# A change to a kernel

A Trainium2 kernel in Tile for eight cores. Each change is traced through the code before it is run; then its result is given, and at the end why.

## The inputs

From the reference program:

~~~python
D_MODEL = 1024
BATCH = 1
SEQ = 512
DEPTH = 2
GRID_W = 64
CTX_LEN = 256
N_DIFF_HEADS = 6
DIFF_HEAD_DIM = 64
DIFF_V_DIM = 2 * DIFF_HEAD_DIM
N_FOURIER_GROUPS = 4
FOURIER_GROUP_DIM = 64
ATTN_QK_W = N_DIFF_HEADS * 2 * DIFF_HEAD_DIM
ATTN_V_W = N_DIFF_HEADS * DIFF_V_DIM
FOURIER_W = N_FOURIER_GROUPS * FOURIER_GROUP_DIM
EVEN_IN_W = 2 * ATTN_QK_W + ATTN_V_W + FOURIER_W
EVEN_MIX_W = ATTN_V_W + FOURIER_W
CONV_K = 3
N_EXPERTS = 16
EC_CAPACITY_FACTOR = 2
D_EXPERT = 1024
ROPE_BASE = 10000.0
Q_BLOCK = 128
EPS = 1e-6
N_EVEN = (DEPTH + 1) // 2
N_ODD = DEPTH // 2
kernel_name = 'hybrid_diffattn_fourier_shortconv_ecmoe_dit'
_drawn_inputs = setup_float32
def setup_float32(seed: int = 0) -> dict:
    key = jax.random.key(0)
    ks = jax.random.split(key, 24)
    def nrm(k, shape, s):
        return jax.random.normal(k, shape, jnp.float32) * s
    D = D_MODEL
    return {
        'x': nrm(ks[0], (BATCH, SEQ, D), 1.0),
        'c': nrm(ks[1], (BATCH, D), 1.0),
        'ctx': nrm(ks[2], (BATCH, CTX_LEN, D), 1.0),
        'c_ctx': nrm(ks[3], (D,), 1.0),
        'ada_w': nrm(ks[4], (DEPTH, D, 6 * D), 0.5 * D ** -0.5),
        'ada_b': nrm(ks[5], (DEPTH, 6 * D), 0.02),
        'norm_mix': 1.0 + nrm(ks[6], (DEPTH, D), 0.02),
        'norm_ffn': 1.0 + nrm(ks[7], (DEPTH, D), 0.02),
        'attn_w_in': nrm(ks[8], (N_EVEN, D, EVEN_IN_W), D ** -0.5),
        'attn_q_norm': 1.0 + nrm(ks[9], (N_EVEN, DIFF_HEAD_DIM), 0.02),
        'attn_k_norm': 1.0 + nrm(ks[10], (N_EVEN, DIFF_HEAD_DIM), 0.02),
        'lam_q1': nrm(ks[11], (N_EVEN, DIFF_HEAD_DIM), 0.1),
        'lam_k1': nrm(ks[12], (N_EVEN, DIFF_HEAD_DIM), 0.1),
        'lam_q2': nrm(ks[13], (N_EVEN, DIFF_HEAD_DIM), 0.1),
        'lam_k2': nrm(ks[14], (N_EVEN, DIFF_HEAD_DIM), 0.1),
        'attn_subln': 1.0 + nrm(ks[15], (N_EVEN, DIFF_V_DIM), 0.02),
        'attn_w_out': nrm(ks[16], (N_EVEN, EVEN_MIX_W, D), EVEN_MIX_W ** -0.5),
        'conv_w_in': nrm(ks[17], (N_ODD, D, 3 * D), D ** -0.5),
        'conv_w': nrm(ks[18], (N_ODD, CONV_K, D), CONV_K ** -0.5),
        'conv_w_out': nrm(ks[19], (N_ODD, D, D), D ** -0.5),
        'router_w': nrm(ks[20], (DEPTH, D, N_EXPERTS), D ** -0.5),
        'moe_w_gate': nrm(ks[21], (DEPTH, N_EXPERTS, D, D_EXPERT), D ** -0.5),
        'moe_w_up': nrm(ks[22], (DEPTH, N_EXPERTS, D, D_EXPERT), D ** -0.5),
        'moe_w_down': nrm(ks[23], (DEPTH, N_EXPERTS, D_EXPERT, D), D_EXPERT ** -0.5),
    }
def setup_float32(seed=0):
    import zlib
    import numpy as np
    out = dict(_drawn_inputs(seed))
    spreads = {}
    factors = {'norm_mix': 4.19,
     'norm_ffn': 6.275,
     'attn_q_norm': 8.0,
     'attn_k_norm': 8.0,
     'lam_k1': 6.627,
     'lam_q2': 7.221,
     'lam_k2': 8.0,
     'attn_subln': 8.0}
    for name, (base, spread) in spreads.items():
        noise = np.random.default_rng([zlib.crc32(name.encode()), seed]).standard_normal(out[name].shape)
        drawn = base * np.exp(spread * noise) if base else spread * noise
        out[name] = __import__('jax').numpy.asarray(drawn.astype(out[name].dtype))
    for name, factor in factors.items():
        out[name] = (out[name] * factor).astype(out[name].dtype)
    return out
def setup_inputs():
    return {k: jnp.asarray(v).astype(jnp.bfloat16) for k, v in setup_float32(0).items()}
~~~

## The kernel

This version passes the check below. Parts that the changes do not touch are left out, as marked.

~~~python
import numpy as np
from concourse import mybir
import concourse.bass as bass
F = mybir.dt
ACT = mybir.ActivationFunctionType
ALU = mybir.AluOpType
AX = mybir.AxisListType
GROUPS = [list(range(8))]
EPS = 1e-6
def input_shard_spec():
    a = ("core_a", "core_b", "hbm")
    return {
        "moe_w_gate": (None, a, None, None),
        "moe_w_up": (None, a, None, None),
        "moe_w_down": (None, a, None, None),
        "ada_w": (None, None, a),
        "ada_b": (None, a),
        "conv_w": (None, None, a),
# ... lines 19 to 25 stand in the diff
    f = inv[d % 16]
    isrow = (d < 32).astype(np.float32)
    sign = np.where((p % 32) < 16, -1.0, 1.0).astype(np.float32)
    r8 = np.arange(8, dtype=np.float32)
    c64 = np.arange(64, dtype=np.float32)
    cr = np.cos(f[:, None] * r8) * isrow[:, None]
    cc = np.cos(f[:, None] * c64) * (1 - isrow)[:, None]
    sr = np.sin(f[:, None] * r8) * (isrow * sign)[:, None]
    sc = np.sin(f[:, None] * c64) * ((1 - isrow) * sign)[:, None]
# ... lines 35 to 41 stand in the diff
    dft = dft.reshape(4, 128, 1024).transpose(1, 0, 2)
    k = np.arange(64)
    a64 = 2 * np.pi * ((k[:, None] * k[None, :]) % 64) / 64
    t64 = np.zeros((8, 64, 64), np.float16)
    for r in range(8):
        j = (r % 2) * 32 + np.arange(32)
        t64[r, :, :32] = np.cos(a64[:, j])
        t64[r, :, 32:] = -np.sin(a64[:, j])
    tok = 4 * p[:, None] + np.arange(4)[None, :]
    oth = (4 * np.arange(128)[None, :] + np.arange(4)[:, None]).reshape(-1)
    import ml_dtypes
    tb = np.where(oth[None, None, :] < tok[:, :, None], -1e-37, 0.0).astype(ml_dtypes.bfloat16)
    return c32, np.ascontiguousarray(dft), t64, tb
def kernel(tc, ins, outs):
# ... lines 56 to 63 left out
    V, S, P, T, Q = nc.vector, nc.scalar, nc.gpsimd, nc.tensor, nc.sync
    pid = nc.partition_id()
    es = contextlib.ExitStack()
    with es:
        cp = es.enter_context(tc.sbuf_pool(name="cp", bufs=1))
        wp = es.enter_context(tc.sbuf_pool(name="wp", bufs=1))
        ps = es.enter_context(tc.psum_pool(name="ps", bufs=1))
        def big(shape, dt, name):
            return ps.tile(shape, dt, name=name, tag="big", bufs=3)
        last = {}
        def chained(q, inst):
            prev = last.get(q)
            if prev is not None:
                tc.add_manual_dep(inst.ins, prev, mybir.DependencyInfo(mybir.DependencyClass.NoSync, mybir.DependencyReason.DATA))
            last[q] = inst.ins.name
            return inst
        def ld(out, in_):
            return chained("q", Q.dma_start(out=out, in_=in_))
        def sml(shape, dt, name):
            return ps.tile(shape, dt, name=name, tag="sml", bufs=2)
        def exchange(jobs, shared):
            with tc.collective(replica_groups=GROUPS, shared_outs=[s[:] for s in shared], sems=len(jobs)) as cc:
                for sem, (o, i, kw, acq) in zip(cc.sems, jobs):
                    inc = cc.remote_dma_broadcast_einops(o, i, remote_sem=sem, **kw)
                    cc.wait_inc(sem, inc, acquire=[acq])
        def col(ap, shape):
            return ap.unsqueeze(2).to_broadcast(shape)
        c32 = cp.tile([128, NC32], F.float32, name="c32")
        rows = cp.tile([32, 128], F.bfloat16, name="rows")
        rows2 = cp.tile([32, 128], F.bfloat16, name="rows2")
        ident_b = cp.tile([128, 128], F.bfloat16, name="ident_b")
        ident_h = cp.tile([128, 128], F.float16, name="ident_h")
        adaw = cp.tile([128, 8, 768], F.bfloat16, name="adaw", tag="adaw")
        adab = cp.tile([1, 2, 768], F.bfloat16, name="adab")
        asrc = ins["ada_w"][0].rearrange("(k p) f -> p k f", p=128)
        ld(rows[0:8], ins["c"][0].rearrange("(k p) -> k p", p=128))
        chained("act0", S.dma_start(out=rows[8:16], in_=ins["c_ctx"][:].rearrange("(k p) -> k p", p=128)))
        for n in range(4):
            ld(adaw[:, 2 * n:2 * n + 2], asrc[:, 2 * n:2 * n + 2])
        chained("act0", S.dma_start(out=rows[16:32], in_=ins["norm_mix"][:].rearrange("l (k p) -> (l k) p", p=128)))
        chained("act0", S.dma_start(out=adab[:], in_=ins["ada_b"][:].unsqueeze(0)))
        S.preload_act_table_set("natural_log_exp_and_others")
        at = tc.sbuf_pool(name="attn", bufs=1)
        A = at.__enter__()
# ... lines 108 to 121 stand in the diff
        mskn, msks = c32[0:4, o0 + 210:o0 + 211], c32[0:4, o0 + 211:o0 + 212]
        V.memset(rows2[:], 0.0)
# ... lines 124 to 140 stand in the diff
        T.transpose(prm_ps[:, 0:32], rows[:], ident_b[0:32, 0:32])
        prm = cp.tile([128, 64], F.float32, name="prm")
        cvec, nmix, nffn = prm[:, 0:16], prm[:, 16:32], prm[:, 32:48]
        gq, gk, subl = prm[:, 48:49], prm[:, 49:50], prm[:, 50:51]
        cw = prm[:, 51:54]
        V.tensor_copy(prm[:, 0:32], prm_ps[:, 0:32])
        sl = cp.tile([128, 16], F.float32, name="sl")
        S.activation(sl[:], cvec, ACT.Exp, scale=-1.0)
# ... lines 149 to 159 left out
        def ada(l, wt, nv):
            ad = sml([128, 6, 2 * nv], F.float32, "ad")
            for k in range(8):
                for j in range(6):
                    T.matmul(ad[:, j], lhsT=wt[:, k, j * 128:(j + 1) * 128], rhs=cv[:, 0:2 * nv, k], start=(k == 0 and j == 0), stop=False, skip_group_check=True)
            for j in range(6):
                T.matmul(ad[:, j], lhsT=adab[0:1, l, j * 128:(j + 1) * 128], rhs=bsel[:, 0:2 * nv], start=False, stop=True, skip_group_check=True)
            adl = cp.tile([128, 6, nv], F.float32, name=f"adl{l}")
            V.tensor_reduce(adl[:], ad[:].rearrange("p j (v h) -> p j v h", h=2), op=ALU.add, axis=AX.X)
            al = cp.tile([128, 8, 6, nv], F.float32, name=f"adall{l}")
            exchange([(al[:], adl[:], dict(repeat="R p j v -> S p R j v"), al[:])], [al])
# ... lines 171 to 183 stand in the diff
        ld_win(2)
        ld(wf[:], wsrc[:, :, bass.ds((pid // 2) * 64 + 2304, 64)])
        ld(t64[:], t64_d[bass.ds(pid, 1)].rearrange("a p f -> (a p) f"))
        ld(rows2[18:19], ins["attn_subln"][:])
        ld(rows2[19:22], ins["conv_w"][0])
        for n, nm in enumerate(["lam_q1", "lam_q2", "lam_k1", "lam_k2"]):
            ld(lamv[:, n], ins[nm][:])
# ... lines 191 to 196 stand in the diff
            if qs[0] == 0:
                wts[l, nm, j] = pool.tile([128, 8, 1024], F.bfloat16, name=f"w{nm}{l}{j}", tag=f"{nm}{j}", bufs=1)
            w = wts[l, nm, j]
            src = ins[nm][l, j].rearrange("(k p) f -> p k f", p=128)
            if gate_src is not None:
                V.tensor_copy(w[0:1, 2 * qs[0], 0:1], gate_src)
            for q in qs:
                ld(w[:, 2 * q:2 * q + 2], src[:, 2 * q:2 * q + 2])
        load_moe(0, 0, WN[0], range(4), wp)
        load_moe(0, 0, WN[1], range(4), wp)
        wo = cp.tile([128, 8, 1024], F.bfloat16, name="wo", tag="wo")
        ld(wo[:, 0:6], ins["attn_w_out"][0, 0:768].rearrange("(k p) f -> p k f", p=128))
# ... lines 209 to 219 stand in the diff
        junk = A.tile([128, 1024], F.bfloat16, name="junk", tag="junk")
        xT = cp.tile([128, 8, 768], F.bfloat16, name="xT", tag="T2")
# ... lines 222 to 389 stand in the diff
        V.tensor_reduce(ls[:], lm[:], op=ALU.add, axis=AX.X)
        S.activation(ls[:], ls[:], ACT.Exp)
        V.tensor_sub(ls[:, 0:1], ls[:, 1:2], ls[:, 0:1])
        V.tensor_scalar_add(ls[:, 0:1], ls[:, 0:1], -0.2)
        lps = sml([128, 1], F.float32, "lps")
        T.matmul(lps[:], lhsT=onesr[:], rhs=ls[:, 0:1], start=True, stop=True)
        neglam = cp.tile([128, 1], F.float32, name="neglam")
        V.tensor_copy(neglam[:], lps[:])
        subl8 = cp.tile([128, 1], F.float32, name="subl8")
        V.tensor_scalar(subl8[:], subl, 0.8, None, op0=ALU.mult)
        oT = cp.tile([128, 512], F.float16, name="oT")
        yF = cp.tile([32, 512], F.float16, name="yF")
        t2_ = A.tile([128, 8, 768], F.float16, name="t2_", tag="T1")
# ... lines 403 to 407 left out
        def pe_scores(*tiles):
            for im in tiles:
                sps[im] = big([128, 1024], F.float32, "sp")
            for o, n in ((0, 512), (512, 256)):
                for x, (qi, ki) in enumerate(((0, 0), (1, 0), (0, 1))):
                    for i, m in tiles:
                        r = slice(m * 64, (m + 1) * 64)
                        chained("pe", T.matmul(sps[i, m][:, o:o + n], lhsT=qhl[r, qi, i * 128:(i + 1) * 128], rhs=khl[r, ki, o:o + n], start=(x == 0), stop=(x == 2)))
        def dve_max(i, m):
            if m == 0:
                sms[i, "nb"] = A.tile([128, 2], F.float32, name="nb", tag="nb", bufs=2)
                sms[i, "sm"] = A.tile([128, 2], F.float32, name="sm", tag="sm", bufs=2)
            nb = sms[i, "nb"]
            chained("dve", V.reduce_max(nb[:, m:m + 1], sps[i, m][:, 0:768], axis=AX.X))
            chained("dve", V.tensor_scalar(nb[:, m:m + 1], nb[:, m:m + 1], nrq[:, i, m:m + 1], None, op0=ALU.mult))
        def act_exp(i, m):
            chained("act", S.activation(a2v[(2 * i + m) % 4], sps[i, m][:, 0:768], ACT.Exp, scale=rq[:, i, m:m + 1],
                                        bias=sms[i, "nb"][:, m:m + 1], accum_out=sms[i, "sm"][:, m:m + 1]))
        def dve_dg(i):
            sm = sms[i, "sm"]
            chained("dve", V.reciprocal(sm[:], sm[:]))
            for m in range(2):
                d0 = (2 * i + m) % 4 * 128
                dgs[i, m] = t2_[:, 6, d0:d0 + 128]
                if m == 0:
                    chained("dve", V.tensor_scalar(dgs[i, m], ident_h[:], sm[:, 0:1], None, op0=ALU.mult))
                else:
                    chained("dve", V.tensor_scalar(dgs[i, m], ident_h[:], sm[:, 1:2], neglam[:], op0=ALU.mult, op1=ALU.mult))
        def pe_probs(i):
            for h in range(2):
                aps = apss[i, h] = sml([128, 3, 128], F.float32, "aps")
# ... lines 439 to 443 left out
        def act_cp(i):
            chained("act", S.copy(aTv(i)[:, 0:3], apss[i, 0][:]))
        def dve_cp(i):
            chained("dve", V.tensor_copy(aTv(i)[:, 3:6], apss[i, 1][:]))
        def pe_pv(i):
            home = sps[i + 2, 1] if i < 2 else big([128, 1024], F.float32, "oo")
            oos[i] = home[:, 768:1024].rearrange("p (a q) -> p a q", a=2)
            for kt in range(6):
                chained("pe", T.matmul(oos[i][:, 0], lhsT=v16[:, kt], rhs=aTv(i)[:, kt], start=(kt == 0), stop=(kt == 5)))
        def act_sq(i):
            osq = orrs[i, "q"] = A.tile([128, 128], F.float16, name="osq", tag="osq", bufs=2)
            chained("act", S.activation(osq[:], oos[i][:, 0], ACT.Square, scale=0.125))
        def pe_ss(i):
            chained("pe", T.matmul(oos[i][:, 1], lhsT=ones_h[:], rhs=orrs[i, "q"][:], start=True, stop=True))
        def act_rs(i):
            orr = orrs[i] = A.tile([128, 128], F.float32, name="orr", tag="orr", bufs=2)
            chained("act", S.activation(orr[:], oos[i][:, 1], ACT.Ln, scale=64.0 / 128, bias=epsc[:]))
            chained("act", S.activation(orr[:], orr[:], ACT.Exp, scale=-0.5))
        def dve_o(i):
            chained("dve", V.scalar_tensor_tensor(oT[:, i * 128:(i + 1) * 128], oos[i][:, 0], subl8[:], orrs[i][:], op0=ALU.mult, op1=ALU.mult))
        def fourier():
            fps = big([32, 512], F.float32, "fps")
            for i in range(4):
                for h in range(2):
                    chained("pe", T.matmul(fps[:], lhsT=z16[:, i, h * 32:(h + 1) * 32], rhs=dft[:, i, h * 512:(h + 1) * 512], start=(i == 0 and h == 0), stop=(i == 3 and h == 1)))
            chained("act", S.mul(yF[:], fps[:], float(1.0 / np.sqrt(512.0 * 64.0))))
        pe_scores((0, 0), (0, 1))
        pe_scores((1, 0))
# ... lines 472 to 479 stand in the diff
        for i in range(4):
            if i < 3:
                act_exp(i + 1, 0)
            dve_dg(i)
            if i < 2:
                pe_scores((i + 2, 0))
            if i > 0:
# ... lines 487 to 493 left out
                pe_scores((i + 2, 1))
                dve_max(i + 2, 0)
            act_cp(i)
            dve_cp(i)
            if i > 0:
                dve_o(i - 1)
            if i == 3:
# ... lines 501 to 506 stand in the diff
        tb = cp.tile([128, 4, 512], F.bfloat16, name="tb")
        ld(tb[:], tb_d[:])
        adaw1 = cp.tile([128, 8, 768], F.bfloat16, name="adaw1", tag="T2")
        asrc1 = ins["ada_w"][1].rearrange("(k p) f -> p k f", p=128)
        for n in range(2):
            ld(adaw1[:, 4 * n:4 * n + 4], asrc1[:, 4 * n:4 * n + 4])
        wc = cp.tile([128, 8, 384], F.bfloat16, name="wc", tag="T3")
        csrc = ins["conv_w_in"][0].rearrange("(k p) f -> p k f", p=128)
        for n in range(3):
            ld(wc[:, :, n * 128:(n + 1) * 128], csrc[:, :, bass.ds(pid * 128 + n * 1024, 128)])
        xoT = cp.tile([128, 8, 64], F.float32, name="xoT")
        tp = sml([128, 8, 64], F.bfloat16, "tpo")
        for k in range(8):
            T.transpose(tp[:, k], xo[:, k * 128:(k + 1) * 128], ident_b[0:64, 0:64])
        S.copy(xoT[:], tp[:])
        wr32 = cp.tile([128, 2, 8, 16], F.float32, name="wr32")
        V.tensor_copy(wr32[:], wrt[:])
        def router_prep(l, ad, nm):
            af = affine(ad, l, 3, 0, "af" + nm, nffn)
            aw = cp.tile([128, 8, 16], F.float32, name="aw" + nm)
            V.tensor_mul(aw[:], wr32[:, l], col(af[:], [128, 8, 16]))
            sp = sml([64, 16], F.float32, "shr")
            for m in range(8):
                T.matmul(sp[:], lhsT=chunk(ad, 3)[:, m:m + 1].to_broadcast([128, 64]), rhs=wr32[:, l, m], start=(m == 0), stop=(m == 7))
            sb = cp.tile([64, 16], F.float32, name="shrb" + nm)
            V.tensor_copy(sb[:], sp[:])
            return af, aw, sb
        rp0 = router_prep(0, ad0, "a")
        at.__exit__(None, None, None)
        B = es.enter_context(tc.sbuf_pool(name="late", bufs=1))
        oTr = cp.tile([128, 8, 64], F.float16, name="oTr")
        yFr = cp.tile([128, 2, 64], F.float16, name="yFr")
# ... lines 539 to 543 left out
        load_moe(0, 1, WN[2], range(4), B, oTr[0:1, 0, 0:1])
        def out_proj(w, rhs_k, gcol, xin, nm, order):
            x1 = cp.tile(B3, F.float32, name="x1" + nm)
            for h in range(2):
                yp = sml([128, 4, 64], F.float32, "yp" + nm)
# ... lines 549 to 552 left out
                for mm in range(4):
                    m = 4 * h + mm
                    V.scalar_tensor_tensor(x1[:, m], yp[:, mm], gcol[:, m:m + 1], xin[:, m], op0=ALU.mult, op1=ALU.add)
            return x1
        def moe(l, x1, rp, sh, gcol, nm, hooks):
            af, aw, shrb = rp
            sqs = B.tile(B3, F.bfloat16, name="nsq", tag="nsq", bufs=1)
            lgm = big([64, 32], F.float32, "lgm")
            lg, ms = lgm[:, 0:16], lgm[:, 16:17]
            htp = big([64, 1024], F.float32, "htp")
            for m in range(8):
                chained("act", S.activation(sqs[:, m], x1[:, m], ACT.Square))
                chained("pe", T.matmul(lg, lhsT=x1[:, m], rhs=aw[:, m], start=(m == 0), stop=(m == 7), skip_group_check=True))
                chained("pe", T.transpose(htp[:, m * 128:(m + 1) * 128], x1[:, m], ident))
            for m in range(8):
                chained("pe", T.matmul(ms, lhsT=sqs[:, m], rhs=mean_b[:, 0:1], start=False, stop=(m == 7), skip_group_check=True))
            r64 = B.tile([64, 1], F.float32, name="r64", tag="r64", bufs=1)
            chained("act", S.activation(r64[:], ms, ACT.Ln, bias=epsc[0:64]))
            chained("act", S.activation(r64[:], r64[:], ACT.Exp, scale=-0.5))
            lgs = B.tile([64, 16], F.float32, name="lgs", tag="lgs", bufs=1)
            chained("dve", V.scalar_tensor_tensor(lgs[:], lg, r64[:], shrb[:], op0=ALU.mult, op1=ALU.add))
            mx = B.tile([64, 1], F.float32, name="mx", tag="mx", bufs=1)
            chained("dve", V.tensor_reduce(mx[:], lgs[:], op=ALU.max, axis=AX.X, negate=True))
            aff = B.tile([64, 16], F.float32, name="aff", tag="aff", bufs=1)
            asum = B.tile([64, 1], F.float32, name="asum", tag="asum", bufs=1)
            chained("act", S.activation(aff[:], lgs[:], ACT.Exp, bias=mx[:], accum_out=asum[:]))
            hm = B.tile([64, 1024], F.float16, name="hm", tag="hm", bufs=1)
            chained("act", S.mul(hm[:, 512:1024], htp[:, 512:1024], r64[:]))
            chained("act", S.preload_act_table_set("silu_and_others"))
            chained("dve", V.reciprocal(asum[:], asum[:]))
            chained("dve", V.tensor_scalar(aff[:], aff[:], asum[:], None, op0=ALU.mult))
            chained("dve", V.tensor_scalar_mul(hm[:, 0:512], htp[:, 0:512], r64[:]))
            acol = B.tile([128, 4, 2], F.float32, name="acol", tag="acol", bufs=1)
            hall = B.tile([128, 4, 1024], F.float16, name="hall", tag="X1", bufs=1)
# ... lines 587 to 591 left out
            for j in range(2):
                ar = sml([128, 4, 128], F.float32, "ar")
                ars.append(ar)
                for i in range(4):
                    chained("pe", T.transpose(ar[:, i], acol[:, i, j:j + 1].to_broadcast([128, 128]), ident))
            rank = B.tile([128, 4, 2], F.float32, name="rank", tag="rank", bufs=1)
            cj = B.tile([128, 512], F.bfloat16, name="cj", tag="cj", bufs=1)
            sel = B.tile([128, 4, 2, 64], F.float16, name="sel", tag="sel", bufs=1)
            selg = B.tile([128, 4, 2, 64], F.float16, name="selg", tag="selg", bufs=1)
            xg = big([128, 8, 128], F.float32, "xg")
            for i in range(4):
                for j in range(2):
                    chained("dve", V.scalar_tensor_tensor(cj[:], ars[j][:].rearrange("p a q -> p (a q)"), acol[:, i, j:j + 1], tb[:, i],
                                                          op0=ALU.subtract, op1=ALU.is_gt, accum_out=rank[:, i, j:j + 1]))
                chained("dve", V.tensor_tensor(sel[:, i], iota.unsqueeze(1).to_broadcast([128, 2, 64]), col(rank[:, i], [128, 2, 64]), op=ALU.is_equal))
# ... lines 607 to 609 left out
            P.tensor_mul(selg[:].rearrange("p i j s -> p (i j) s"), sel[:].rearrange("p i j s -> p (i j) s"),
                         col(acol[:].rearrange("p i j -> p (i j)"), [128, 8, 64]))
            xg16 = B.tile([128, 8, 128], F.float16, name="xg16", tag="xg16", bufs=1)
            for m in range(4):
                chained("dve", V.tensor_scalar(xg16[:, m], xg[:, m], af[:, m:m + 1], sh[:, m:m + 1], op0=ALU.mult, op1=ALU.add))
                chained("act", S.activation(xg16[:, m + 4], xg[:, m + 4], ACT.Identity, scale=af[:, m + 4:m + 5], bias=sh[:, m + 4:m + 5]))
            hooks["gather"](xg16)
            act = B.tile([128, 2, 8, 64], F.float16, name="act", tag="act", bufs=1)
            for j in range(2):
                gu = big([128, 2, 2, 4, 64], F.float32, "gu")
                w2 = [wts[l, WN[0], j], wts[l, WN[1], j]]
# ... lines 621 to 657 left out
            for pr in range(4):
# ... lines 659 to 663 left out
                i_ = cps[:].rearrange("p m (s t) -> p m s t", s=8)
# ... lines 665 to 762 left out
        tp = sml([64, 1024], F.bfloat16, "otp")
# ... lines 764 to 775 left out
~~~

## The check

Each version is built for the chip and then run in the instruction-level simulator with its race detector on. The run must end, and the outputs must be finite and agree with the reference within bounds. A version can fail by a data race, a semaphore race, a deadlock, NaN or inf, wrong values, a read of memory that it has not written, or a refusal by the build. The simulator fills memory that was never written with NaN and refuses most reads of bytes that still belong to an earlier tile. Tile gives a tile its slot at its first write; tiles of one tag take their slots in the order in which the code first writes them, while other ready work may be reordered; a deadlock over slots is found when the kernel is built.

## Change 1, to the kernel above

~~~diff
--- before.py
+++ after.py
@@ -19,7 +19,6 @@
     }
 def _tables():
     p = np.arange(128)
-    ident = np.eye(128, dtype=np.float32)
     block = (p[:, None] // 64 == p[None, :] // 64).astype(np.float32)
     inv = 10000.0 ** (-np.arange(16, dtype=np.float32) / 16)
     d = p % 64
@@ -35,7 +34,7 @@
     sel2 = np.stack([(p < 64), (p >= 64)], 1).astype(np.float32)
     iota = np.broadcast_to(np.arange(64, dtype=np.float32), (128, 64))
     masks = np.stack([p == 3, p == 1], 1).astype(np.float32)
-    c32 = np.concatenate([ident, block, cr, cc, sr, sc, sel2, iota, masks], 1).astype(np.float32)
+    c32 = np.concatenate([block, cr, cc, sr, sc, sel2, iota, masks], 1).astype(np.float32)
     t = np.arange(512)
     ang = 2 * np.pi * ((t[:, None] * t[None, :]) % 512) / 512
     dft = np.concatenate([np.cos(ang), np.sin(ang)], 1).astype(np.float16)
@@ -108,14 +107,13 @@
         xs = A.tile([128, 6, 1024], F.bfloat16, name="xs", tag="T1")
         xsrc = ins["x"][0].rearrange("(i p) d -> p i d", p=128)
         ld(xs[:, 0:2], xsrc[:, 0:2])
-        ld(xs[:, 2:4], xsrc[:, 2:4])
         win = cp.tile([128, 8, 384], F.bfloat16, name="win", tag="T3")
         wf = A.tile([128, 8, 64], F.bfloat16, name="wf")
         t64 = A.tile([64, 64], F.float16, name="t64")
         xo = A.tile([64, 1024], F.bfloat16, name="xo")
         lamv = cp.tile([1, 4, 64], F.bfloat16, name="lamv")
-        ident, block = c32[:, 0:128], c32[:, 128:256]
-        o0 = 256
+        block = c32[:, 0:128]
+        o0 = 128
         cr, cc_, sr, sc_ = (c32[:, o0:o0 + 8], c32[:, o0 + 8:o0 + 72], c32[:, o0 + 72:o0 + 80], c32[:, o0 + 80:o0 + 144])
         sel2 = c32[:, o0 + 144:o0 + 146]
         iota = c32[:, o0 + 146:o0 + 210]
@@ -124,17 +122,18 @@
         epsc = cp.tile([128, 1], F.float32, name="epsc")
         V.memset(epsc[:], EPS)
         idf = A.tile([128, 128], F.float32, name="idf", tag="nhi")
+        ident_ = cp.tile([128, 128], F.float32, name="ident")
+        ident = ident_[:]
         P.iota(idf[:], pattern=[[1, 128]], base=0, channel_multiplier=-1, allow_small_or_imprecise_dtypes=True)
         V.tensor_scalar(ident_b[:], idf[:], 0.0, None, op0=ALU.is_equal)
         V.tensor_scalar(ident_h[:], idf[:], 0.0, None, op0=ALU.is_equal)
+        V.tensor_scalar(ident, idf[:], 0.0, None, op0=ALU.is_equal)
         mean_b = cp.tile([128, 128], F.bfloat16, name="mean_b")
         V.memset(mean_b[:], 1.0 / 1024)
         ones_h = cp.tile([128, 128], F.float16, name="ones_h")
         V.memset(ones_h[:], 1.0)
         onesr = cp.tile([1, 128], F.float32, name="onesr")
         V.memset(onesr[:], 1.0)
-        ones4 = cp.tile([128, 4], F.float32, name="ones4")
-        V.memset(ones4[:], 1.0)
         epsw = cp.tile([4, 128], F.bfloat16, name="epsw")
         V.memset(epsw[:], 0.25 * 64 * EPS)
         prm_ps = sml([128, 64], F.bfloat16, "prm_ps")
@@ -171,13 +170,14 @@
             return al[:].rearrange("p R j v -> p (R j) v"), adl
         ad0, adl0 = ada(0, adaw, 2)
         wsrc = ins["attn_w_in"][0].rearrange("(k p) f -> p k f", p=128)
-        V.tensor_copy(win[0:1, 0, 128:129], adl0[0:1, 0, 0:1])
+        V.tensor_copy(xs[0:1, 2, 0:1], adl0[0:1, 0, 0:1])
         def ld_win(n):
             ld(win[:, :, n * 128:(n + 1) * 128], wsrc[:, :, bass.ds(pid * 128 + n * 768, 128)])
+        ld(xs[:, 2:4], xsrc[:, 2:4])
         ld_win(1)
         ld(c32[:], c32_d[:])
+        ld(xs[:, 4:6], ins["ctx"][0].rearrange("(i p) d -> p i d", p=128))
         ld_win(0)
-        ld(xs[:, 4:6], ins["ctx"][0].rearrange("(i p) d -> p i d", p=128))
         ld(rows2[0:16], ins["norm_ffn"][:].rearrange("l (k p) -> (l k) p", p=128))
         for r, nm in ((16, "attn_q_norm"), (17, "attn_k_norm")):
             ld(rows2[r:r + 1].rearrange("a (b c) -> a b c", b=2), ins[nm][:].unsqueeze(1).to_broadcast([1, 2, 64]))
@@ -191,6 +191,9 @@
         ld(xo[:], ins["x"][0, bass.ds(pid * 64, 64), :])
         dft = cp.tile([128, 4, 1024], F.float16, name="dft", tag="adaw")
         ld(dft[:], dft_d[:])
+        s1 = wp.tile([128, 4096], F.float32, name="s1", tag="moe_w_down0", bufs=1)
+        s2 = wp.tile([128, 4096], F.float32, name="s2", tag="moe_w_up1", bufs=1)
+        s3 = wp.tile([128, 4096], F.float32, name="s3", tag="moe_w_gate1", bufs=1)
         wts = {}
         WN = ("moe_w_gate", "moe_w_up", "moe_w_down")
         def load_moe(l, j, nm, qs, pool, gate_src=None):
@@ -209,11 +212,17 @@
         ld(wo[:, 6:8], ins["attn_w_out"][0, 768:1024].rearrange("(p u) f -> p u f", u=2))
         wrt = cp.tile([128, 2, 8, 16], F.bfloat16, name="wrt")
         ld(wrt[:], ins["router_w"][:].rearrange("l (k p) e -> p l k e", p=128))
-        load_moe(0, 1, WN[0], range(4), wp)
-        load_moe(0, 1, WN[1], range(4), wp)
-        load_moe(0, 0, WN[2], range(4), wp)
         def chunk(a, c, v=0):
             return a[:, c * 8:(c + 1) * 8, v]
+        def pe(*a_, **k_):
+            return chained("pe", T.matmul(*a_, **k_))
+        def act(*a_, **k_):
+            return chained("act", S.activation(*a_, **k_))
+        def affine(src, l, c_sh, v, nm, which, mul=1.0):
+            a = cp.tile([128, 8], F.float32, name=nm)
+            V.tensor_scalar(a[:], chunk(src, c_sh + 1, v), 1.0, mul, op0=ALU.add, op1=ALU.mult)
+            V.tensor_mul(a[:], a[:], which[:, l * 8:(l + 1) * 8])
+            return a
         ssq = A.tile([128, 6], F.float32, name="ssq")
         rsx = A.tile([128, 6], F.float32, name="rsx")
         nrx = A.tile([128, 6], F.float32, name="nrx")
@@ -222,168 +231,219 @@
         nrow4 = A.tile([4, 768], F.bfloat16, name="nrow4")
         n2row = A.tile([4, 768], F.bfloat16, name="n2row")
         nhi = A.tile([4, 768], F.bfloat16, name="nhi", tag="nhi")
-        nps = big([128, 1024], F.float32, "nps")
-        def token_stats(a, b):
-            S.activation(ssq[:, a:b], ssq[:, a:b], ACT.Ln, scale=1.0 / 1024, bias=epsc[:])
-            S.activation(nrx[:, a:b], ssq[:, a:b], ACT.Exp, scale=0.5)
-            S.activation(rsx[:, a:b], ssq[:, a:b], ACT.Exp, scale=-0.5)
-            for i in range(a, b):
-                dg = A.tile([128, 128], F.float32, name="dg", tag="dg", bufs=2)
-                V.tensor_scalar_mul(dg[:], ident_b[:], nrx[:, i:i + 1])
-                T.matmul(nps[0:4, i * 128:(i + 1) * 128], lhsT=ones4[:], rhs=dg[:], start=True, stop=True)
-            n = slice(a * 128, b * 128)
-            V.tensor_copy(nhi[:, n], nps[0:4, n])
-            V.scalar_tensor_tensor(nrow4[:, n], nhi[:, n], mskn, nps[0:4, n], op0=ALU.mult, op1=ALU.subtract)
-            S.activation(n2row[:, n], nps[0:4, n], ACT.Square)
-        for i in range(6):
-            S.activation(junk[:], xs[:, i], ACT.Square, accum_out=ssq[:, i:i + 1])
-            tp = sml([128, 8, 128], F.bfloat16, "tp")
-            for k in range(8):
-                T.transpose(tp[:, k], xs[:, i, k * 128:(k + 1) * 128], ident_b[:])
-            V.tensor_copy(xT[:, :, i * 128:(i + 1) * 128], tp[:])
-            if i == 3:
-                token_stats(0, 4)
-        token_stats(4, 6)
-        def affine(src, l, c_sh, v, nm, which, mul=1.0):
-            a = cp.tile([128, 8], F.float32, name=nm)
-            V.tensor_scalar(a[:], chunk(src, c_sh + 1, v), 1.0, mul, op0=ALU.add, op1=ALU.mult)
-            V.tensor_mul(a[:], a[:], which[:, l * 8:(l + 1) * 8])
-            return a
-        ax = affine(ad0, 0, 0, 0, "ax", nmix)
-        ac = affine(ad0, 0, 0, 1, "ac", nmix)
         sh4 = A.tile([128, 2, 8, 4], F.bfloat16, name="sh4")
-        for v in range(2):
-            V.tensor_copy(sh4[:, v], col(chunk(ad0, 0, v), [128, 8, 4]))
-            V.tensor_sub(sh4[:, v, :, 2], chunk(ad0, 0, v), sh4[:, v, :, 0])
         whi = A.tile([128, 8, 384], F.bfloat16, name="whi", tag="T4")
         wlo = A.tile([128, 8, 384], F.bfloat16, name="wlo", tag="T5")
         wvx = A.tile([128, 8, 192], F.float16, name="wvx")
         wvc = A.tile([128, 8, 128], F.float16, name="wvc")
-        for k in range(8):
-            S.mul(whi[:, k, 0:128], win[:, k, 128:256], ax[:, k:k + 1])
-            V.scalar_tensor_tensor(wlo[:, k, 0:128], win[:, k, 128:256], ax[:, k:k + 1], whi[:, k, 0:128], op0=ALU.mult, op1=ALU.subtract)
-        for k in range(8):
-            S.mul(whi[:, k, 128:256], win[:, k, 0:128], ax[:, k:k + 1])
-            V.scalar_tensor_tensor(wlo[:, k, 128:256], win[:, k, 0:128], ax[:, k:k + 1], whi[:, k, 128:256], op0=ALU.mult, op1=ALU.subtract)
-        for k in range(8):
-            S.mul(whi[:, k, 256:384], win[:, k, 128:256], ac[:, k:k + 1])
-            V.scalar_tensor_tensor(wlo[:, k, 256:384], win[:, k, 128:256], ac[:, k:k + 1], whi[:, k, 256:384], op0=ALU.mult, op1=ALU.subtract)
-        wfT = A.tile([64, 8, 128], F.bfloat16, name="wfT", tag="junk")
-        tp = sml([64, 8, 128], F.bfloat16, "tpf")
-        for k in range(8):
-            T.transpose(tp[:, k], wf[:, k], ident_b[:])
-        S.copy(wfT[:], tp[:])
-        gp = sml([128, 8, 64], F.float32, "gp")
-        for k in range(8):
-            T.matmul(gp[:, k], lhsT=wfT[:, k], rhs=t64[:], start=True, stop=True)
-        G = A.tile([128, 8, 64], F.float16, name="G")
-        S.copy(G[:], gp[:])
-        for k in range(8):
-            P.tensor_scalar(wvx[:, k, 0:128], win[:, k, 256:384], ax[:, k:k + 1], None, op0=ALU.mult)
-            P.tensor_scalar(wvx[:, k, 128:192], G[:, k], ax[:, k:k + 1], None, op0=ALU.mult)
-        for k in range(8):
-            P.tensor_scalar(wvc[:, k], win[:, k, 256:384], ac[:, k:k + 1], None, op0=ALU.mult)
-        cosT = A.tile([128, 8, 64], F.float32, name="cosT")
-        sinT = A.tile([128, 8, 64], F.float32, name="sinT")
-        P.tensor_tensor(cosT[:], col(cr, [128, 8, 64]), cc_.unsqueeze(1).to_broadcast([128, 8, 64]), op=ALU.add)
-        P.tensor_tensor(sinT[:], col(sr, [128, 8, 64]), sc_.unsqueeze(1).to_broadcast([128, 8, 64]), op=ALU.add)
-        cosT, sinT = cosT[:].rearrange("p a b -> p (a b)"), sinT[:].rearrange("p a b -> p (a b)")
-        t1_ = A.tile([128, 2, 1280], F.float32, name="qksq", tag="T1")
+        t1_ = s2[:, 0:2560].rearrange("p (a b) -> p a b", a=2)
         qk, sq = t1_[:, 0], t1_[:, 1]
         srow4 = A.tile([4, 832], F.bfloat16, name="srow4")
         shi = A.tile([4, 832], F.bfloat16, name="shi", tag="nhi")
+        rkf = s3[:, 0:1536].rearrange("p (a b) -> p a b", a=2)
+        rk, kf = rkf[:, 0], rkf[:, 1]
+        rt = s1[:, 2048:3584].rearrange("p (a b) -> p a b", a=3)
+        khl = A.tile([128, 2, 768], F.float16, name="khl", tag="khl")
+        qhl = A.tile([128, 2, 512], F.bfloat16, name="qhl")
+        wtmp = [s1[:, 1024 * n:1024 * n + 1024].rearrange("p (a b) -> p a b", a=8) for n in range(2)]
+        rq = A.tile([128, 4, 2], F.float32, name="rq")
+        nrq = A.tile([128, 4, 2], F.float32, name="nrq")
+        shuf = [(i + 16) % 32 for i in range(32)]
+        cosf, sinf = s2[:, 2560:3072], s2[:, 3072:3584]
+        cosT, sinT = (t_.rearrange("p (a b) -> p a b", a=8) for t_ in (cosf, sinf))
+        v16 = A.tile([128, 6, 128], F.float16, name="v16")
+        z16 = A.tile([128, 4, 64], F.float16, name="z16")
         kp = big([128, 1024], F.float32, "kp")
-        qp = big([128, 512], F.float32, "qp")
         swp = big([128, 1024], F.float32, "swp")
-        def proj(dst, n0, n, wc):
-            for hl, w in ((0, whi), (1, wlo)):
-                for k in range(8):
-                    T.matmul(dst, lhsT=w[:, k, wc:wc + 128], rhs=xT[:, k, n0:n0 + n], start=(hl == 0 and k == 0), stop=False)
+        qs = big([128, 1024], F.float32, "qs")
+        qp, ssk = qs[:, 0:512], qs[:, 512:1024]
+        def xt(i):
+            tp = sml([128, 8, 128], F.bfloat16, "tp")
+            for k in range(8):
+                chained("pe", T.transpose(tp[:, k], xs[:, i, k * 128:(k + 1) * 128], ident_b[:]))
+            chained("dve", V.tensor_copy(xT[:, :, i * 128:(i + 1) * 128], tp[:]))
+        def square(i):
+            act(junk[:], xs[:, i], ACT.Square, accum_out=ssq[:, i:i + 1])
+        def norms(a, b):
+            act(ssq[:, a:b], ssq[:, a:b], ACT.Ln, scale=1.0 / 1024, bias=epsc[:])
+            act(nrx[:, a:b], ssq[:, a:b], ACT.Exp, scale=0.5)
+        def norm_rows(a, b):
+            nps = sml([4, (b - a) * 128], F.float32, "nps")
+            for i in range(a, b):
+                pe(nps[:, (i - a) * 128:(i - a + 1) * 128], lhsT=nrx[:, i:i + 1].to_broadcast([128, 4]), rhs=ident, start=True, stop=True)
+            return nps
+        def norm_out(nps, a, b):
+            n = slice(a * 128, b * 128)
+            chained("act", S.copy(nhi[:, n], nps[:]))
+            chained("dve", V.scalar_tensor_tensor(nrow4[:, n], nhi[:, n], mskn, nps[:], op0=ALU.mult, op1=ALU.subtract))
+        def norm_sq(nps, a, b):
+            act(n2row[:, a * 128:b * 128], nps[:], ACT.Square)
+        def wmul(eng, q, tmp, src, a):
+            for h in range(2):
+                k = slice(4 * h, 4 * h + 4)
+                chained(q, eng.tensor_tensor(tmp[:, k], src[:, k], col(a[:, k], [128, 4, 128]), op=ALU.mult))
+        def whi_(tmp, c, h):
+            k = slice(4 * h, 4 * h + 4)
+            chained("act", S.copy(whi[:, k, c:c + 128], tmp[:, k]))
+        def wlo_(eng, q, tmp, c):
+            for h in range(2):
+                k = slice(4 * h, 4 * h + 4)
+                chained(q, eng.tensor_tensor(wlo[:, k, c:c + 128], tmp[:, k], whi[:, k, c:c + 128], op=ALU.subtract))
+        def proj(dst, w, n0, n, wc, first):
+            for k in range(8):
+                pe(dst, lhsT=w[:, k, wc:wc + 128], rhs=xT[:, k, n0:n0 + n], start=(first and k == 0), stop=False)
         def shift(dst, n0, n, s0):
-            T.matmul(dst, lhsT=srow4[:, s0:s0 + 128], rhs=nrow4[:, n0:n0 + n], start=False, stop=True)
-        def evac(a, n, src, g):
-            S.mul(qk[:, a:a + n], src, g)
-            S.activation(sq[:, a:a + n], src, ACT.Square)
+            pe(dst, lhsT=srow4[:, s0:s0 + 128], rhs=nrow4[:, n0:n0 + n], start=False, stop=True)
         def srows(v, o, w0, w1):
             for k in range(8):
-                T.matmul(swp[0:4, o:o + w1 - w0], lhsT=sh4[:, v, k], rhs=win[:, k, w0:w1], start=(k == 0), stop=(k == 7))
-        def srows_out(a, b):
-            S.copy(shi[:, a:b], swp[0:4, a:b])
-            V.scalar_tensor_tensor(srow4[:, a:b], shi[:, a:b], msks, swp[0:4, a:b], op0=ALU.mult, op1=ALU.subtract)
+                pe(swp[0:4, o:o + w1 - w0], lhsT=sh4[:, v, k], rhs=win[:, k, w0:w1], start=(k == 0), stop=(k == 7))
+        def srows_out(a, b, src):
+            chained("act", S.copy(shi[:, a:b], src))
+            chained("dve", V.scalar_tensor_tensor(srow4[:, a:b], shi[:, a:b], msks, src, op0=ALU.mult, op1=ALU.subtract))
+        def sums(dst, a, n):
+            pe(dst, lhsT=block, rhs=sq[:, a:a + n], start=True, stop=False)
+            pe(dst, lhsT=epsw[:], rhs=n2row[:, a:a + n], start=False, stop=True)
+        def rinv(dst, src, scale):
+            act(dst, src, ACT.Ln, scale=scale)
+            act(dst, dst, ACT.Exp, scale=-0.5)
+        def dve(i_):
+            return chained("dve", i_)
+        def pool(i_):
+            return chained("pool", i_)
+        for i in range(2):
+            xt(i)
+            square(i)
+        for i in range(2, 4):
+            xt(i)
+            square(i)
+        norms(0, 4)
+        nps0 = norm_rows(0, 4)
+        ax = affine(ad0, 0, 0, 0, "ax", nmix)
+        wmul(V, "dve", wtmp[0], win[:, :, 128:256], ax)
+        ac = affine(ad0, 0, 0, 1, "ac", nmix)
+        for v in range(2):
+            dve(V.tensor_copy(sh4[:, v], col(chunk(ad0, 0, v), [128, 8, 4])))
+            dve(V.tensor_sub(sh4[:, v, :, 2], chunk(ad0, 0, v), sh4[:, v, :, 0]))
+        wmul(P, "pool", wtmp[1], win[:, :, 128:256], ac)
+        whi_(wtmp[0], 0, 0)
+        whi_(wtmp[0], 0, 1)
+        wlo_(V, "dve", wtmp[0], 0)
+        proj(kp[:, 0:512], whi, 0, 512, 0, True)
+        srows(0, 128, 128, 256)
+        norm_out(nps0, 0, 4)
+        square(4)
+        srows_out(128, 256, swp[0:4, 128:256])
+        norm_sq(nps0, 0, 4)
+        proj(kp[:, 0:512], wlo, 0, 512, 0, False)
+        shift(kp[:, 0:512], 0, 512, 128)
+        pool(P.tensor_tensor(cosT, col(cr, [128, 8, 64]), cc_.unsqueeze(1).to_broadcast([128, 8, 64]), op=ALU.add))
+        pool(P.tensor_tensor(sinT, col(sr, [128, 8, 64]), sc_.unsqueeze(1).to_broadcast([128, 8, 64]), op=ALU.add))
         prm_p2 = sml([128, 32], F.bfloat16, "prm_p2")
-        T.transpose(prm_p2[:], rows2[:], ident_b[0:32, 0:32])
-        V.tensor_copy(prm[:, 32:54], prm_p2[:, 0:22])
-        proj(kp[:, 0:512], 0, 512, 0)
-        srows(0, 0, 0, 384)
-        srows(1, 512, 128, 384)
-        srows_out(0, 384)
-        srows_out(512, 768)
-        shift(kp[:, 0:512], 0, 512, 128)
-        evac(0, 512, kp[:, 0:512], gk)
-        proj(qp[:], 0, 512, 128)
-        shift(qp[:], 0, 512, 0)
-        evac(768, 512, qp[:], gq)
-        ssk = big([128, 1024], F.float32, "ssk")
-        def sums(a, n):
-            T.matmul(ssk[:, a:a + n], lhsT=block, rhs=sq[:, a:a + n], start=True, stop=False)
-            T.matmul(ssk[:, a:a + n], lhsT=epsw[:], rhs=n2row[:, a:a + n], start=False, stop=True)
-        proj(kp[:, 512:768], 512, 256, 256)
+        chained("pe", T.transpose(prm_p2[:], rows2[:], ident_b[0:32, 0:32]))
+        dve(V.tensor_copy(prm[:, 32:54], prm_p2[:, 0:22]))
+        wmul(V, "dve", wtmp[0], win[:, :, 0:128], ax)
+        whi_(wtmp[1], 256, 0)
+        whi_(wtmp[1], 256, 1)
+        xt(4)
+        xt(5)
+        whi_(wtmp[0], 128, 0)
+        act(sq[:, 0:512], kp[:, 0:512], ACT.Square)
+        whi_(wtmp[0], 128, 1)
+        wlo_(V, "dve", wtmp[0], 128)
+        chained("act", S.mul(qk[:, 0:512], kp[:, 0:512], gk))
+        proj(qp, whi, 0, 512, 128, True)
+        sums(ssk, 0, 512)
+        rinv(rk[:, 0:512], ssk, 1.0 / 64)
+        srows(0, 0, 0, 128)
+        srows(1, 512, 128, 256)
+        def rope(a, dst, tmp):
+            pool(P.tensor_mul(dst, qk[:, a:a + 512], cosf))
+            dve(V.stream_shuffle(tmp, qk[:, a:a + 512], shuf))
+            dve(V.tensor_mul(tmp, tmp, sinf))
+            return lambda: dve(V.tensor_add(dst, dst, tmp))
+        add_k = rope(0, kf[:, 0:512], rt[:, 0])
+        wlo_(V, "dve", wtmp[1], 256)
+        srows_out(0, 128, swp[0:4, 0:128])
+        srows_out(512, 640, swp[0:4, 512:640])
+        square(5)
+        norms(4, 6)
+        proj(qp, wlo, 0, 512, 128, False)
+        shift(qp, 0, 512, 0)
+        nps1 = norm_rows(4, 6)
+        pool(P.tensor_tensor(wvx[:, :, 0:128], win[:, :, 256:384], col(ax[:], [128, 8, 128]), op=ALU.mult))
+        add_k()
+        dve(V.tensor_mul(kf[:, 0:512], kf[:, 0:512], rk[:, 0:512]))
+        norm_out(nps1, 4, 6)
+        norm_sq(nps1, 4, 6)
+        chained("act", S.mul(qk[:, 768:1280], qp, gq))
+        qf = rt[:, 2]
+        add_q = rope(768, qf, rt[:, 1])
+        act(sq[:, 768:1280], qp, ACT.Square)
+        chained("act", S.copy(khl[:, 0, 0:512], kf[:, 0:512]))
+        proj(kp[:, 512:768], whi, 512, 256, 256, True)
+        proj(kp[:, 512:768], wlo, 512, 256, 256, False)
         shift(kp[:, 512:768], 512, 256, 512)
-        sums(0, 512)
-        evac(512, 256, kp[:, 512:768], gk)
-        srv = sml([4, 64], F.float32, "srv")
-        for k in range(8):
-            T.matmul(srv[:], lhsT=sh4[:, 0, k], rhs=G[:, k], start=(k == 0), stop=(k == 7))
-        S.copy(shi[:, 384:448], srv[:])
-        V.scalar_tensor_tensor(srow4[:, 384:448], shi[:, 384:448], msks, srv[:], op0=ALU.mult, op1=ALU.subtract)
-        sums(512, 256)
-        rkf = cp.tile([128, 2, 768], F.float32, name="rkf", tag="T3")
-        rk, kf = rkf[:, 0], rkf[:, 1]
-        for a, b in ((0, 512), (512, 768)):
-            S.activation(rk[:, a:b], ssk[:, a:b], ACT.Ln, scale=1.0 / 64)
-            S.activation(rk[:, a:b], rk[:, a:b], ACT.Exp, scale=-0.5)
-        ssq_ps = ssk[:, 768:776].rearrange("p (a b) -> p a b", a=4)
+        srows(0, 256, 256, 384)
+        srows(1, 640, 256, 384)
+        act(sq[:, 512:768], kp[:, 512:768], ACT.Square)
+        chained("act", S.mul(qk[:, 512:768], kp[:, 512:768], gk))
+        skc = sml([128, 272], F.float32, "skc")
+        ssq_ps = skc[:, 256:264].rearrange("p (a b) -> p a b", a=4)
+        sums(skc[:, 0:256], 512, 256)
         for i in range(4):
-            T.matmul(ssq_ps[:, i], lhsT=sq[:, 768 + i * 128:768 + (i + 1) * 128], rhs=sel2, start=True, stop=False)
-            T.matmul(ssq_ps[:, i], lhsT=n2row[:, i * 128:(i + 1) * 128], rhs=epsw[:, 0:2], start=False, stop=True)
-        rq = A.tile([128, 4, 2], F.float32, name="rq")
-        nrq = A.tile([128, 4, 2], F.float32, name="nrq")
-        S.activation(rq[:], ssq_ps, ACT.Ln)
-        S.activation(rq[:], rq[:], ACT.Exp, scale=-0.5)
-        V.tensor_scalar(nrq[:], rq[:], -1.0, None, op0=ALU.mult)
-        shuf = [(i + 16) % 32 for i in range(32)]
-        rt = A.tile([128, 3, 512], F.float32, name="rt", tag="T4")
-        khl = A.tile([128, 2, 768], F.float16, name="khl", tag="T5")
-        qhl = A.tile([128, 2, 512], F.bfloat16, name="qhl")
-        def rope(a, dst, tmp):
-            V.stream_shuffle(tmp, qk[:, a:a + 512], shuf)
-            P.tensor_mul(dst, qk[:, a:a + 512], cosT)
-            V.tensor_mul(tmp, tmp, sinT)
-            V.tensor_add(dst, dst, tmp)
-        rope(0, kf[:, 0:512], rt[:, 0])
-        V.tensor_mul(kf[:, 0:512], kf[:, 0:512], rk[:, 0:512])
-        S.copy(khl[:, 0, 0:512], kf[:, 0:512])
-        V.tensor_sub(khl[:, 1, 0:512], kf[:, 0:512], khl[:, 0, 0:512])
-        qf = rt[:, 2]
-        rope(768, qf, rt[:, 1])
-        S.copy(qhl[:, 0], qf)
-        V.tensor_sub(qhl[:, 1], qf, qhl[:, 0])
-        V.tensor_mul(kf[:, 512:768], qk[:, 512:768], rk[:, 512:768])
-        S.copy(khl[:, 0, 512:768], kf[:, 512:768])
-        V.tensor_sub(khl[:, 1, 512:768], kf[:, 512:768], khl[:, 0, 512:768])
-        v16 = A.tile([128, 6, 128], F.float16, name="v16")
-        z16 = A.tile([128, 4, 64], F.float16, name="z16")
-        def v_proj(i):
-            vp = sml([128, 192], F.float32, "vp")
-            n = 192 if i < 4 else 128
-            w = wvx if i < 4 else wvc
-            s0 = 256 if i < 4 else 640
+            pe(ssq_ps[:, i], lhsT=sq[:, 768 + i * 128:768 + (i + 1) * 128], rhs=sel2, start=True, stop=False)
+            pe(ssq_ps[:, i], lhsT=n2row[:, i * 128:(i + 1) * 128], rhs=epsw[:, 0:2], start=False, stop=True)
+        dve(V.tensor_sub(khl[:, 1, 0:512], kf[:, 0:512], khl[:, 0, 0:512]))
+        add_q()
+        rinv(rk[:, 512:768], skc[:, 0:256], 1.0 / 64)
+        chained("act", S.copy(qhl[:, 0], qf))
+        dve(V.tensor_mul(kf[:, 512:768], qk[:, 512:768], rk[:, 512:768]))
+        dve(V.tensor_sub(qhl[:, 1], qf, qhl[:, 0]))
+        chained("act", S.copy(khl[:, 0, 512:768], kf[:, 512:768]))
+        dve(V.tensor_sub(khl[:, 1, 512:768], kf[:, 512:768], khl[:, 0, 512:768]))
+        rinv(rq[:], ssq_ps, 1.0)
+        dve(V.tensor_scalar(nrq[:], rq[:], -1.0, None, op0=ALU.mult))
+        act(rsx[:], ssq[:], ACT.Exp, scale=-0.5)
+        srows_out(256, 384, swp[0:4, 256:384])
+        srows_out(640, 768, swp[0:4, 640:768])
+        pool(P.tensor_tensor(wvc[:], win[:, :, 256:384], col(ac[:], [128, 8, 128]), op=ALU.mult))
+        def v_proj(h):
+            vp = sml([128, 3, 128], F.float32, "vp")
+            for j in range(3):
+                i = 3 * h + j
+                w, s0 = (wvx, 256) if i < 4 else (wvc, 640)
+                for k in range(8):
+                    pe(vp[:, j], lhsT=xT[:, k, i * 128:(i + 1) * 128], rhs=w[:, k, 0:128], start=(k == 0), stop=False)
+                pe(vp[:, j], lhsT=nrow4[:, i * 128:(i + 1) * 128], rhs=srow4[:, s0:s0 + 128], start=False, stop=True)
+                chained("act", S.mul(v16[:, i], vp[:, j], rsx[:, i:i + 1]))
+        def z_proj():
+            wfT = A.tile([64, 8, 128], F.bfloat16, name="wfT", tag="junk")
+            tp = sml([64, 8, 128], F.bfloat16, "tpf")
             for k in range(8):
-                chained("pe", T.matmul(vp[:, 0:n], lhsT=xT[:, k, i * 128:(i + 1) * 128], rhs=w[:, k, 0:n], start=(k == 0), stop=False))
-            chained("pe", T.matmul(vp[:, 0:n], lhsT=nrow4[:, i * 128:(i + 1) * 128], rhs=srow4[:, s0:s0 + n], start=False, stop=True))
-            chained("act", S.mul(v16[:, i], vp[:, 0:128], rsx[:, i:i + 1]))
-            if i < 4:
-                chained("act", S.mul(z16[:, i], vp[:, 128:192], rsx[:, i:i + 1]))
+                chained("pe", T.transpose(tp[:, k], wf[:, k], ident_b[:]))
+            chained("act", S.copy(wfT[:], tp[:]))
+            gp = sml([128, 8, 64], F.float32, "gp")
+            for k in range(8):
+                pe(gp[:, k], lhsT=wfT[:, k], rhs=t64[:], start=True, stop=True)
+            G = A.tile([128, 8, 64], F.float16, name="G")
+            chained("act", S.copy(G[:], gp[:]))
+            pool(P.tensor_tensor(wvx[:, :, 128:192], G[:], col(ax[:], [128, 8, 64]), op=ALU.mult))
+            return G
+        def z_rows(G):
+            srv = sml([4, 64], F.float32, "srv")
+            for k in range(8):
+                pe(srv[:], lhsT=sh4[:, 0, k], rhs=G[:, k], start=(k == 0), stop=(k == 7))
+            srows_out(384, 448, srv[:])
+        def z_out():
+            zp = sml([128, 4, 64], F.float32, "zp")
+            for i in range(4):
+                for k in range(8):
+                    pe(zp[:, i], lhsT=xT[:, k, i * 128:(i + 1) * 128], rhs=wvx[:, k, 128:192], start=(k == 0), stop=False)
+                pe(zp[:, i], lhsT=nrow4[:, i * 128:(i + 1) * 128], rhs=srow4[:, 384:448], start=False, stop=True)
+                chained("act", S.mul(z16[:, i], zp[:, i], rsx[:, i:i + 1]))
+        load_moe(0, 1, WN[0], range(4), wp)
+        load_moe(0, 1, WN[1], range(4), wp)
+        load_moe(0, 0, WN[2], range(4), wp)
         lm = cp.tile([1, 2, 64], F.float32, name="lm")
         V.tensor_mul(lm[:], lamv[:, 0:2], lamv[:, 2:4])
         ls = cp.tile([1, 2], F.float32, name="ls")
@@ -472,8 +532,8 @@
         dve_max(0, 0)
         act_exp(0, 0)
         dve_max(0, 1)
-        for i in range(6):
-            v_proj(i)
+        v_proj(0)
+        v_proj(1)
         act_exp(0, 1)
         pe_scores((1, 1))
         dve_max(1, 0)
@@ -501,6 +561,11 @@
                 fourier()
             pe_pv(i)
             act_sq(i)
+            if i == 0:
+                Gz = z_proj()
+            if i == 1:
+                z_rows(Gz)
+                z_out()
         pe_ss(3)
         act_rs(3)
         dve_o(3)
~~~

### Trace

1. Hunks in order.
 - Tables: `ident` leaves `c32`, and its columns shift by 128 (`o0 = 128`).
 - Loads: `xs[:, 2:4]` moves behind the ada exchange. The gate write moves from `win` to `xs[0:1, 2, 0:1]`. `xs[:, 4:6]` goes ahead of `ld_win(0)`.
 - Constants: a new `ident_` tile is built from `idf`, and `ones4` goes.
 - Scratch: `s1`, `s2`, `s3` are taken in `wp` under the tags `moe_w_down0`, `moe_w_up1`, `moe_w_gate1`. The three matching `load_moe` calls move later.
 - The large hunk rewrites norms, weight scaling, projections, rope and V/Z work as one sequence chained on "pe", "act", "dve" and "pool". `rkf`, `rt`, `qksq`, `cosT` and `sinT` become views of `s1` to `s3`. `khl` gets its own tag. `qs` merges `qp` and `ssk`. `nps` moves to "sml", and `skc` is new there.
 - Tail: `v_proj` runs twice with three tiles each. `z_proj`, `z_rows` and `z_out` enter the `for i in range(4)` loop at i = 0 and 1.

2. Tables and `c32`. Does an index go astray? `block` is now columns 0:128, and `cr` starts at 128, so the later offsets keep their distance from `o0`. The new `ident_` holds `idf == 0`, and `idf[p, q] = q - p`, which is the identity. Its first printed reader in the changed code is `norm_rows`, after that write. `NC32` is defined in lines not shown; it is not guessed at.

3. Load gate. `V.tensor_copy(xs[0:1, 2, 0:1], adl0[0:1, 0, 0:1])` writes one bf16 element, and the DMA into `xs[:, 2:4]` overwrites it. This is a tracked write after write on one tile. `adl0` depends on the ada weights and on `rows`, both issued earlier on "q", so the queue does not wait on itself here. `win` is first written by `ld_win(1)`. `xs[:, 4:6]` has its own DMA before `xt(4)`. Every byte that `xt` reads is loaded.

4. Scratch in `wp`. Each of `s1` to `s3` is 4096 × 4 = 16384 bytes per partition, and a weight tile is 8 × 1024 × 2 = 16384, so the tag sizes do not grow. Does a weight tile take its slot while the scratch is still needed? Views:
 - `s1`: `wtmp` at 0:2048 and `rt` at 2048:3584.
 - `s2`: qk/sq at 0:2560, cos at 2560:3072, sin at 3072:3584.
 - `s3`: 0:1536.

 The views do not overlap. All printed uses of these views stand before `load_moe(0, 1, WN[0], range(4), wp)`. The scratch tiles are the first holders of those tags, and their last uses precede the weights' first writes.

5. PSUM "big". Three slots hold `kp`, `swp` and `qs`; the next "big" tiles are the `sp` ones. All three have their last reads printed ahead of `pe_scores((0, 0), (0, 1))`. `qs` splits at column 512, a 2 KiB bank edge, so the `qp` and `ssk` groups lie in different banks and one `start` cannot clear the other's bits. That closes.

6. PSUM "sml", two slots. The order is four `tp`, `nps`, `prm_p2`, two `tp`, `nps`, `skc`, `vp`. `nps0` has its last read in `norm_sq(nps0, 0, 4)`, before `prm_p2` and `tp(4)`. `tp(5)` is the tile that needs nothing of `nps0` but its release, and that release is already due. `skc` is 272 × 4 = 1088 bytes, one bank. Its key-sum group is finished before the `ssq_ps` groups start.

7. SBUF tags in `A`, whose pool is opened with `bufs=1`. Three tiles carry the tag "nhi": `idf`, `nhi` (`A.tile([4, 768], ..., name="nhi", tag="nhi")`) and `shi` (`A.tile([4, 832], ..., name="shi", tag="nhi")`). One slot serves them in order of first write. The question is whether each is finished before the next is first written. `idf` is: the identities read it at the start.

8. Uses of `nhi` and `shi` in the new sequence:
 - `norm_out(nps0, 0, 4)`: `S.copy(nhi[:, n], nps[:])` with n = 0:512, then the DVE read of `nhi`. This is the first write of `nhi`.
 - `srows_out(128, 256, swp[0:4, 128:256])`: `S.copy(shi[:, a:b], src)`. This is the first write of `shi`.
 - `srows_out(0, 128, ...)` and `srows_out(512, 640, ...)`: more of `shi`.
 - `norm_out(nps1, 4, 6)`: `S.copy(nhi[:, n], nps[:])` with n = 512:768, so `nhi` is written and read again.
 - `srows_out(256, 384, ...)`, `srows_out(640, 768, ...)` and finally `z_rows`: `shi` again.

 The removed code finished both `token_stats` calls, all uses of `nhi`, before `srows_out(0, 384)` touched `shi`. The lifetimes were disjoint there and interleave here.

9. Does the slot rule turn that into a cycle? `nhi`'s release depends on all its accessors, the copy and the DVE operation of `norm_out(nps1, 4, 6)` included. `shi`'s first copy needs that release, as there is one slot. The copy for `nps1` is chained on "act" behind the `shi` copy: both go through `chained("act", ...)`, and `srows_out(128, 256)` comes earlier. So the `shi` copy waits for the release of `nhi`, the release waits for the `nps1` copy, and that copy waits for the `shi` copy.

10. Could the scheduler reorder its way out? The "act" edges forbid moving the `nps1` copy forward. Data forbids it too: `srow4[:, 128:256]` comes from `shi`, and `shift(kp[:, 0:512], 0, 512, 128)` needs it. On "pe" that shift stands ahead of `norm_rows(4, 6)`, which produces `nps1`. Letting `shi` go first is no way out, since `nhi` is first written earlier and holds the slot. The cycle exists on every schedule.

11. Remaining places. `nrx[:, i:i + 1].to_broadcast([128, 4])` against `ident` gives the four norm rows, fp32 into PSUM. `P.tensor_tensor` operands (`wtmp`, `win`, `ax`, `cr`, `wvx`, `G`) all lie in SBUF, so the Trainium skill's rule that GpSimd cannot reach PSUM is kept. `rsx` is written for all six columns before `v_proj(0)`. `t2_` takes T1 after `xs`, whose last uses are `xt(5)` and `square(5)`. Space: `khl` adds 3072 bytes, while `cosT` and `sinT` (4096) and the two `dg` buffers (1024) go, so pool `A` does not grow. Lines 403 to 407 and 439 to 443 are not shown.

12. Weighing. No other fault was found in the printed lines. The slot cycle between `nhi` and `shi` is certain on every order and is met when the kernel is built, before any value is computed. The forecast is a deadlock over the single "nhi" slot.

Verdict before the run: it deadlocks (chance of passing: 4 in 100).

### Result

The version deadlocked.

~~~text
concourse.bass_interp.DeadlockException: Deadlock detected!
Tile shi_287 (needed by I-385, InstTensorCopy from kernel.py::301) is waiting for a slot of tag 'nhi' of pool 'attn' (bufs=1); all of that tag's slots are held by nhi_280.
If the tiles on a line above must be live at the same time, raise bufs= for their tag or give some of them another tag.
Core 0, ins I-386, InstTensorScalarPtr from kernel.py::302 deadlocked waiting for instruction I-385, InstTensorCopy from kernel.py::301 to complete in instruction I-386
Core 0, ins I-387, InstActivation from kernel.py::220 deadlocked waiting for instruction I-385, InstTensorCopy from kernel.py::301 to start in instruction I-387
Core 0, ins I-396, InstMatmult from kernel.py::218 deadlocked waiting for instruction I-386, InstTensorScalarPtr from kernel.py::302 to complete in instruction I-396
Core 0, ins I-400, InstMatmult from kernel.py::342 deadlocked waiting for instruction I-396, InstMatmult from kernel.py::218 to start in instruction I-400
Core 0, ins I-401, InstTensorCopy from kernel.py::343 deadlocked waiting for instruction I-400, InstMatmult from kernel.py::342 to complete in instruction I-401
Core 0, ins I-401, InstTensorCopy from kernel.py::343 deadlocked waiting for instruction I-386, InstTensorScalarPtr from kernel.py::302 to start in instruction I-401
Core 0, ins I-402, InstTensorTensor from kernel.py::284 deadlocked waiting for instruction I-401, InstTensorCopy from kernel.py::343 to start in instruction I-402
Core 0, ins I-403, InstTensorTensor from kernel.py::284 deadlocked waiting for instruction I-402, InstTensorTensor from kernel.py::284 to start in instruction I-403
Core 0, ins I-404, InstTensorCopy from kernel.py::287 deadlocked waiting for instruction I-387, InstActivation from kernel.py::220 to start in instruction I-404
Core 0, ins I-405, InstTensorCopy from kernel.py::287 deadlocked waiting for instru
~~~

## Trying a fix

Steps 8 to 10 found this fault. In the message, `shi_287` is the `shi` tile whose first copy, I-385, wants the single "nhi" slot (`bufs=1`) of pool 'attn'; `nhi_280` holds it until the chained `nps1` accesses. Both tiles must live together, so `shi` needs its own slot.

~~~diff
--- before.py
+++ after.py
@@ -240,5 +240,5 @@
         qk, sq = t1_[:, 0], t1_[:, 1]
         srow4 = A.tile([4, 832], F.bfloat16, name="srow4")
-        shi = A.tile([4, 832], F.bfloat16, name="shi", tag="nhi")
+        shi = A.tile([4, 832], F.bfloat16, name="shi", tag="shi")
         rkf = s3[:, 0:1536].rearrange("p (a b) -> p a b", a=2)
         rk, kf = rkf[:, 0], rkf[:, 1]
~~~

The first `shi` copy no longer waits for `nhi`; `idf` is finished before `nhi` begins. The slot adds 1664 bytes while "nhi" shrinks from 1664 to 1536, a net 1536. Pool `A` had given up 5120 and gained 3072 bytes, so it still ends 512 smaller. "junk", T1 and the `wp` tags have disjoint lifetimes in code order, as do the two "sml" slots. What remains is a numeric or left-out-line fault hidden by the deadlock; that risk is small. Chance of passing: 90 in 100.

The patched version passed the check.

The run confirms that a slot of its own for `shi` closes the deadlock and that no second fault stood behind it in this check; the patched version was not run on a chip. The patch cures the fault and keeps the whole change and its interleaving. It gives up only 1536 bytes per partition net, as the forecast counts. `idf` may stay under "nhi", since the identities finish with it before `nhi` is written.

## Why change 1 failed

The deciding rule is Tile's: a slot passes on only after the earlier tile's last access. The message reports the wait that follows from it, with `shi` waiting for the slot that `nhi` holds. Before the change, both `token_stats` calls, with every use of `nhi`, came before any `srows_out` wrote `shi`. The two lifetimes were disjoint, so one slot was enough.

On a chip. The build stops while the instructions are being ordered, so no program exists and nothing reaches a chip.

The trace in hindsight. The forecast was right, and by the real cause. Steps 8 and 9 decided it: the interleaved uses, then the "act" chain that closes the cycle. Step 10 correctly added the data path through `shift`.

Step 3 is false in 'both issued earlier on "q"': `rows[8:16]`, which holds `c_ctx`, and `adab` go through "act0"; only `rows[0:8]` and `adaw` use "q". Step 6 is false in "`tp(5)` is the tile that needs nothing of `nps0` but its release": once `nps0` and `prm_p2` fill the two slots, `tp(4)` is the first that may wait for one of them. Its list of "sml" tiles also leaves out `lps`, which the code writes between `skc` and `vp`. None of this changes the verdict.

The patched version differs only in the tag of `shi`, so its pass supports the scratch, PSUM and space checks of steps 4 to 6 and 11. Lines 403 to 407 and 439 to 443 stayed unseen.

To carry over. When a reordering interleaves the uses of two tiles that share a tag with `bufs=1`, list every access of both in the new order. If the first tile is accessed again after the second's first write, and queue chains or data hold that order, the build deadlocks. With more buffers the same happens once more tiles of the tag must live together than there are slots.
